# A change to a kernel

A Trainium2 kernel in Tile for eight cores. Each change is traced through the code before it is run; then its result is given, and at the end why.

## The inputs

From the reference program:

~~~python
D_MODEL = 2048
BATCH = 1
SEQ = 256
DEPTH = 2
GRID_W = 64
CTX_LEN = 256
N_MIXERS = 2
MIXER_MLA = 0
MIXER_FOURIER = 1
N_MLA_LAYERS = (DEPTH + 1) // 2
N_FNO_LAYERS = DEPTH // 2
N_HEADS = 16
Q_LORA = 512
KV_LORA = 512
QK_NOPE = 128
QK_ROPE = 64
V_DIM = 128
ROPE_BASE = 10000.0
Q_BLOCK = 128
SM_SCALE = (QK_NOPE + QK_ROPE) ** -0.5
FNO_GROUPS = 8
FNO_GROUP_DIM = D_MODEL // FNO_GROUPS
D_FF = 5632
CONV_W = 3
NORM_EPS = 1e-6
N_MOD = 6
kernel_name = "hybrid_mla_fnet_convffn_dit"
_drawn_inputs = setup_float32
def setup_float32(seed: int = 0) -> dict:
    key = jax.random.key(0)
    ks = jax.random.split(key, 20)
    nrm = jax.random.normal
    f32 = jnp.float32
    D = D_MODEL
    return {
        "x": nrm(ks[0], (BATCH, SEQ, D), f32),
        "c": nrm(ks[1], (BATCH, D), f32),
        "ctx": nrm(ks[2], (BATCH, CTX_LEN, D), f32),
        "c_ctx": nrm(ks[3], (D,), f32),
        "ada_w": nrm(ks[4], (DEPTH, D, N_MOD * D), f32) * D ** -0.5,
        "ada_b": nrm(ks[5], (DEPTH, N_MOD * D), f32) * 0.02,
        "norm1_g": 1.0 + 0.02 * nrm(ks[6], (DEPTH, D), f32),
        "norm2_g": 1.0 + 0.02 * nrm(ks[7], (DEPTH, D), f32),
        "mla_w_dqkv": nrm(ks[8], (N_MLA_LAYERS, D, Q_LORA + KV_LORA + QK_ROPE), f32) * D ** -0.5,
        "mla_q_norm_g": 1.0 + 0.02 * nrm(ks[9], (N_MLA_LAYERS, Q_LORA), f32),
        "mla_kv_norm_g": 1.0 + 0.02 * nrm(ks[10], (N_MLA_LAYERS, KV_LORA), f32),
        "mla_w_uq": nrm(ks[11], (N_MLA_LAYERS, Q_LORA, N_HEADS * (QK_NOPE + QK_ROPE)), f32) * Q_LORA ** -0.5,
        "mla_w_ukv": nrm(ks[12], (N_MLA_LAYERS, KV_LORA, N_HEADS * (QK_NOPE + V_DIM)), f32) * KV_LORA ** -0.5,
        "mla_w_o": nrm(ks[13], (N_MLA_LAYERS, N_HEADS * V_DIM, D), f32) * (N_HEADS * V_DIM) ** -0.5,
        "fno_w": nrm(ks[14], (N_FNO_LAYERS, D, D), f32) * D ** -0.5,
        "ffn_w_up": nrm(ks[15], (DEPTH, D, 2 * D_FF), f32) * D ** -0.5,
        "ffn_conv_w": nrm(ks[16], (DEPTH, CONV_W, 2 * D_FF), f32) * CONV_W ** -0.5,
        "ffn_conv_b": nrm(ks[17], (DEPTH, 2 * D_FF), f32) * 0.02,
        "ffn_w_down": nrm(ks[18], (DEPTH, D_FF, D), f32) * D_FF ** -0.5,
        "final_norm_g": 1.0 + 0.02 * nrm(ks[19], (D,), f32),
    }
def setup_float32(seed=0):
    import zlib
    import numpy as np
    out = dict(_drawn_inputs(seed))
    spreads = {}
    factors = {'norm1_g': 6.941,
     'norm2_g': 2.841,
     'mla_q_norm_g': 8.0,
     'mla_kv_norm_g': 8.0,
     'ffn_conv_b': 3.589,
     'final_norm_g': 2.922}
    for name, (base, spread) in spreads.items():
        noise = np.random.default_rng([zlib.crc32(name.encode()), seed]).standard_normal(out[name].shape)
        drawn = base * np.exp(spread * noise) if base else spread * noise
        out[name] = __import__('jax').numpy.asarray(drawn.astype(out[name].dtype))
    for name, factor in factors.items():
        out[name] = (out[name] * factor).astype(out[name].dtype)
    return out
def setup_inputs():
    return {k: jnp.asarray(v).astype(jnp.bfloat16) for k, v in setup_float32(0).items()}
~~~

## The kernel

This version passes the check below. Parts that the changes do not touch are left out, as marked.

~~~python
import numpy as np
import ml_dtypes
import contextlib
import concourse.bass as bass
import concourse.tile as tile
from concourse import mybir
BF = mybir.dt.bfloat16
F32 = mybir.dt.float32
F16 = mybir.dt.float16
ALU = mybir.AluOpType
ACTF = mybir.ActivationFunctionType
AX = mybir.AxisListType
DEP = mybir.DependencyInfo(mybir.DependencyClass.Sync, mybir.DependencyReason.DATA)
G8 = [list(range(8))]
A8 = ("core_a", "core_b", "hbm")
D = 2048
EPS = 1e-6
DFF = 5632
FF = DFF // 8
SM = 192 ** -0.5
CAP = 1100000
def input_shard_spec():
# ... lines 23 to 35 left out
def _tables():
# ... lines 37 to 58 left out
    C, S = np.cos(th) / 16.0, np.sin(th) / 16.0
# ... lines 60 to 64 left out
class _K:
    def __init__(self, tc, ins, outs):
        self.tc, self.nc, self.ins, self.outs = tc, tc.nc, ins, outs
        self.loads = []
        self.q = []
        self.pending = None
        self.ncoll = 0
    def load(self, out, in_):
        self.q.append((out, in_))
    def mark(self, name):
        self.q.append(name)
    def gate(self, ins, name):
        self.pending = ins
        self.pump(name)
    def pump(self, name):
        while True:
            e = self.q.pop(0)
            if isinstance(e, str):
                assert e == name, (e, name)
                return
            i = self.issue(*e)
            if self.pending is not None:
                self.tc.add_manual_dep(i.ins, self.pending.ins.name, DEP, reason="gate")
                self.pending = None
    def issue(self, out, in_):
# ... lines 90 to 94 left out
        for prev, m in reversed(self.loads):
            tot += m
            if tot > CAP:
                self.tc.add_manual_dep(i.ins, prev.ins.name, DEP, reason="window")
# ... lines 99 to 101 left out
    def coll(self, outs, sems):
        self.ncoll += 1
        return self.tc.collective(replica_groups=G8, shared_outs=outs, sems=sems)
    def run(self):
# ... lines 106 to 111 left out
        with contextlib.ExitStack() as st:
            P = lambda name, bufs=1: st.enter_context(tc.sbuf_pool(name=name, bufs=bufs))
# ... lines 114 to 118 left out
            ET = mybir.EngineType
            with tc.manual_schedule(engines={ET.PE, ET.Activation, ET.DVE, ET.Pool, ET.SP}):
                self.body(early_d, trig_d, late_d)
    def mm(self, shape=(128, 512), dt=F32):
        return self.psp.tile(list(shape), dt, name="mm", tag="mm")
    def sm(self, shape, dt=F32):
        return self.psm.tile(list(shape), dt, name="smt", tag="smt", bufs=2)
    def warm(self, n):
        ps = self.sm([128, 256])
        for _ in range(int(2 * n)):
            self.nc.tensor.matmul(ps[:], self.fill[:, 0:128], self.fill[:], start=True, stop=True)
    def body(self, early_d, trig_d, late_d):
        tc, nc, ins = self.tc, self.nc, self.ins
        cp, wp, tp = self.cp, self.wp, self.tp
        V, A, T, PL = nc.vector, nc.scalar, nc.tensor, nc.gpsimd
        T_ = lambda shape, dt, name, tag=None: cp.tile(list(shape), dt, name=name, tag=tag or name)
# ... lines 135 to 142 left out
        rc_ = T_([32, 128], BF, "rows_c")
        PL.dma_start(out=rc_[0:16, :], in_=ins["c"].rearrange("o (k p) -> (o k) p", p=128))
        PL.dma_start(out=rc_[16:32, :], in_=ins["c_ctx"].rearrange("(k p) -> k p", p=128))
        A.dma_start(out=early[:], in_=early_d[:, :])
        rows = T_([28, 128], BF, "rows")
        rowsB = T_([14, 128], BF, "rowsB")
        PL.dma_start(out=rows[0:4, :], in_=ins["norm1_g"].rearrange("l (t p) -> (l t) p", p=128))
        gpid = PL.partition_id()
        adab = ins["ada_b"].rearrange("l (m f) -> (l m) f", f=2048)
        for t in range(2):
            PL.dma_start(out=rows[4 + 12 * t : 16 + 12 * t, :],
                         in_=adab[:, t * 128 : t * 128 + 1920][:, bass.ds(gpid * 256, 128)])
        self.fill = early
# ... lines 156 to 158 left out
        pls = [wp.tile([128, 8, 192 + 64 * i], F16, name=f"pl{i}", tag=f"dnw{i}", bufs=1) for i in range(2)]
        rc1 = [wp.tile([128, 8, 192 + 64 * i], F16, name=f"rc1{i}", tag="dnw2" if i else "late", bufs=1) for i in range(2)]
        G = {}
        ada = {}
        def load_ada(l, m, halves=None, brk=None):
            if halves:
                hs_ = [wp.tile([128, 8, 256], BF, name="adah", tag=t, bufs=1) for t in halves]
                sl = lambda k: (hs_[k // 8], k % 8)
            else:
                w = wp.tile([128, 16, 256], BF, name="adaw", tag="adaw", bufs=3)
# ... lines 169 to 183 left out
        wdq = wp.tile([128, 2, 1152], BF, name="wdq", tag="wdq", bufs=1)
# ... lines 185 to 188 left out
        wuq = wp.tile([128, 4, 512], BF, name="wuq")
        usrc = ins["mla_w_uq"].rearrange("o (t p) n -> p (o t) n", p=128)
        self.load(wuq[:, :, 0:384], usrc)
        wukv = wp.tile([128, 4, 512], BF, name="wukv", tag="wukv", bufs=1)
# ... lines 193 to 203 left out
        def load_col(w, src):
            for q in range(4):
                self.load(w[:, q * 4 : q * 4 + 4, :], src[:, q * 4 : q * 4 + 4, :])
        load_ada(0, 2)
        wo = wp.tile([128, 16, 256], BF, name="wo", tag="wo", bufs=1)
        wsrc = ins["mla_w_o"].rearrange("o (t p) n -> p (o t) n", p=128)
        load_ada(0, 4)
        for q in range(4):
            self.load(wo[:, q * 4 : q * 4 + 4, :], wsrc[:, q * 4 : q * 4 + 4, :])
        up, dn = {}, {}
        dnt = wp.tile([128, 2048], BF, name="dnt")
        def load_up(l, g, marks={}):
            c0, n, vo = ((0, 256, 256), (256, 448, 512))[g]
            w = wp.tile([128, 16, vo + n], BF, name=f"up{g}", tag=f"up{g}", bufs=1)
# ... lines 218 to 220 left out
            for t in range(2):
                for r0, h in [(r0, h) for r0 in range(0, 8, m) for h in range(2)] if g or not t else [(r0, h) for h in range(2) for r0 in (0, 4)]:
# ... lines 223 to 231 left out
                        else:
                            self.load(wv[:, t, r0 : r0 + m, h * vo : h * vo + n], src)
            up[l, g] = w
        def load_dn(l):
            src = ins["ffn_w_down"][l]
            ws = []
            for jj in range(3):
                w = wp.tile([128, 2 if jj < 2 else 1, 2048], BF, name="dnw", tag=f"dnw{jj}", bufs=1)
# ... lines 240 to 252 left out
        ones32 = T_([128, 128], F32, "ones32")
        PL.memset(ones32[:], 1.0)
        sst = T_([128, 4], F32, "sst")
        xsq = T_([128, 4, 256], BF, "xsq", "pT0")
        ssp = T_([128, 8], BF, "ssp")
        ssx = T_([128, 8, 8], BF, "ssx")
        for i in (2, 3, 0, 1):
            A.activation(xsq[:, i, :], xtok[:, i // 2, i % 2, :], ACTF.Square, accum_out=sst[:, i : i + 1])
        cps = self.sm([128, 32], BF)
        T.transpose(cps[:], rc_[:, :], ident[0:32, 0:32])
        cs = T_([128, 16, 2], F16, "cs")
# ... lines 264 to 268 left out
        with self.coll([ssx[:]], 1) as cc:
            inc = cc.remote_dma_broadcast_einops(ssx[:], ssp[:], remote_sem=cc.sems[0], repeat="R p f -> S p R f")
            PL.dma_start(out=rowsB[4:8, :], in_=ins["mla_q_norm_g"].rearrange("l (t p) -> (l t) p", p=128))
            PL.dma_start(out=rowsB[8:12, :], in_=ins["mla_kv_norm_g"].rearrange("l (t p) -> (l t) p", p=128))
            PL.dma_start(out=rowsB[0:4, :], in_=ins["norm2_g"].rearrange("l (t p) -> (l t) p", p=128))
            PL.dma_start(out=rowsB[12:14, :], in_=ins["final_norm_g"].rearrange("(t p) -> t p", p=128))
            sel = T_([128, 2, 32], BF, "sel")
            PL.dma_start(out=sel[:], in_=self.sel_d[:, bass.ds(gpid * 64, 64)].rearrange("p (s i) -> p s i", s=2))
            cc.wait_inc(cc.sems[0], inc, acquire=[ssx[:]])
        vec = T_([128, 28], F32, "vec")
# ... lines 279 to 287 left out
        def gemv_mm(l, m, both=False):
            w = ada[l, m]
            n = 2 if both else 1
            ps = self.sm([128, 2, 2])
            for t in range(2):
                for k in range(16):
                    T.matmul(ps[:, t, 0:n], w(k, t), cs[:, k, 0:n],
                             start=k == 0, stop=k == 15)
            gps[l, m] = ps
        def gemv_part(l, m, ks):
            w = ada[l, m]
            if ks[0] == 0:
                gps[l, m] = self.sm([128, 2, 2])
            for t in range(2):
                for k in ks:
                    T.matmul(gps[l, m][:, t, 0:1], w(k, t), cs[:, k, 0:1],
                             start=k == 0 and t == 0, stop=k == 15 and t == 1)
        def gemv_add(l, m, both=False, out=None):
            ps = gps[l, m]
            o = out if out is not None else T_([128, 2, 2], F32, f"mod{l}{m}")
            b = adabv[:, l, m, :]
            if both:
                V.tensor_tensor(o[:], ps[:], b.unsqueeze(2).broadcast_to([128, 2, 2]), ALU.add)
            else:
                V.tensor_tensor(o[:, :, 0], ps[:, :, 0], b, ALU.add)
            mods[l, m] = o
            return o
        def gemv(l, m, both=False, out=None):
            gemv_mm(l, m, both)
            return gemv_add(l, m, both, out)
        def gvec(l, m, g, name, both=False, k=float(D) ** 0.5):
            o = mods[l, m]
            r = T_([128, 2, 2], F32, name)
            gs = T_([128, 2], F32, name + "s")
            V.tensor_scalar(gs[:], g, k, None, ALU.mult)
            for t in range(2):
                n = 2 if both else 1
                V.tensor_scalar(r[:, t, 0:n], o[:, t, 0:n], 1.0, gs[:, t : t + 1], ALU.add, ALU.mult)
            return r
        xps_ = []
        for g in (1, 0):
            xp = self.mm([128, 2, 256], BF)
            for s in range(2):
                for t in range(2):
                    T.transpose(xp[:, t, s * 128 : (s + 1) * 128], xtok[:, g, s, t * 128 : (t + 1) * 128], ident)
            xps_.append(xp)
        gps[0, 1] = self.sm([128, 2, 2])
        for q in range(4):
            for t in range(2):
# ... lines 337 to 341 left out
            if q == 2:
                vps = self.mm([128, 28], BF)
                T.transpose(vps[:], rows[:, :], ident[0:28, 0:28])
                V.tensor_copy(vec[:], vps[:])
# ... lines 346 to 353 left out
        with self.coll([r[:] for r in rc1] + [bpr[:]], 3) as cc:
            def wkv(t, c0):
                return wdq[:, t, c0 : c0 + 128]
            def dq(i, k):
                ev = A.copy if i else V.tensor_copy
                pl = pls[i]
                if k == 0:
                    ps = self.mm([128, 2, 256])
                    for j2 in range(2):
                        j = 2 * i + j2
# ... lines 364 to 368 left out
                else:
                    ps = self.mm()
                    c0 = 512 + (2 * i + k - 1) * 128
                    for t in range(2):
# ... lines 373 to 379 left out
            V.tensor_scalar(r1l[:], sstot[:], 1.0 / D, EPS, ALU.mult, ALU.add)
            PL.tensor_copy(wdq[:, :, 1088:1152], wdq[:, :, 1024:1088])
            PL.tensor_tensor(r1t[:], r1l[:], mhalf[:], ALU.pow)
            incs = []
            for k in range(4):
# ... lines 385 to 399 left out
            def send1(i):
                incs.append(cc.remote_dma_broadcast_einops(rc1[i][:], pls[i][:], remote_sem=cc.sems[i],
                                                           rearrange="R p S f -> S p R f"))
# ... lines 403 to 409 left out
            V.tensor_copy(xT[:], xps_[0][:])
            psB = self.sm([128, 14])
            for j in range(4):
                for t in range(2):
# ... lines 414 to 426 left out
            inc0, inc = incs
            psRB = self.mm([128, 160])
            for s in range(2):
                T.matmul(psRB[:], ones32[:], dgr[:, s, 0:5, :], start=s == 0, stop=s == 1)
            rb1 = T_([128, 5, 32], F32, "rb1", "pT0")
            V.tensor_copy(rb1[:], psRB[:].rearrange("p (c i) -> p c i", i=32))
            psE = self.sm([96, 1])
            for s in range(2):
                T.matmul(psE[:], dgr[:, s, 5:8, :], ones32[:, 0:1], start=s == 0, stop=s == 1)
# ... lines 436 to 438 left out
            for h in range(2):
                qrz[h] = T_([128, 256], F16, f"qrz{h}")
                PL.memset(qrz[h][:], 0.0)
            PL.memset(act[64:128, 5, :], 0.0)
            PL.tensor_copy(wuq[:, :, 384:512].rearrange("p j (h f) -> p j h f", h=2),
                           wuq[:, :, 0:384].rearrange("p j (h f) -> p j h f", h=2)[:, :, :, 128:192])
            cvr = T_([8, 1408], BF, "cvr", "S0")
            for (nm, r0, n) in (("ffn_conv_w", 0, 6), ("ffn_conv_b", 6, 2)):
                src = ins[nm]
                src = src.rearrange("l k (h f) -> (l k) h f", h=2) if n == 6 else src.rearrange("l (h f) -> l h f", h=2)
                PL.dma_start(out=cvr[r0 : r0 + n, 0:1280].rearrange("a (h f) -> a h f", h=2),
                             in_=src[:, :, bass.ds(gpid * FF, 640)])
                PL.dma_start(out=cvr[r0 : r0 + n, 1280:1408].rearrange("a (h f) -> a h f", h=2),
                             in_=src[:, :, bass.ds(gpid * FF + 640, 64)])
            cc.wait_inc(cc.sems[0], inc0, acquire=[rc1[0][:]])
            cc.wait_inc(cc.sems[2], incb, acquire=[bpr[:]])
            cc.wait_inc(cc.sems[1], inc, acquire=[rc1[1][:]])
        for i in range(2):
            PL.tensor_tensor(trig[:, i * 256 : (i + 1) * 256].rearrange("p (a b) -> p a b", a=4),
                             trig_c[:, i, 0:4].unsqueeze(2).broadcast_to([128, 4, 64]),
                             trig_c[:, i, 4:68].unsqueeze(1).broadcast_to([128, 4, 64]), ALU.mult)
# ... lines 460 to 466 left out
        late = wp.tile([128, 1536], BF, name="late", tag="late", bufs=1)
        self.load(late[:, 0:512], late_d[:, :])
        fno = wp.tile([128, 16, 256], BF, name="fno", tag="wo", bufs=1)
# ... lines 470 to 479 left out
        rck = wp.tile([128, 8, 320], F16, name="rck", tag="up1", bufs=1)
        with self.coll([rcq[:], rck[:]], 2) as cc:
            vps = self.sm([128, 14], BF)
            T.transpose(vps[:], rowsB[:, :], ident[0:14, 0:14])
            V.tensor_copy(vecB[:], vps[:])
# ... lines 485 to 497 left out
            V.tensor_tensor(brb[:, 384:448].rearrange("p (g i) -> p g i", g=2),
                            bs[:, 12:14].unsqueeze(2).broadcast_to([128, 2, 32]), rb1[:, 3:5, :], ALU.mult)
            psA = [self.mm([128, 192 + 64 * i]) for i in range(2)]
            def rowsum(i):
                for r in range(8):
                    T.matmul(psA[i][:], ident, rc1[i][:, r, :], start=r == 0, stop=False)
            def rowshift(i):
                T.matmul(psA[i][:], ident, brb[:, 192 * i : 448 if i else 192], start=False, stop=True)
                A.activation(csq[:, i * 192 : (i + 1) * 192], psA[i][:, 0:192], ACTF.Square)
            def colgain(i):
                V.tensor_tensor(cg[:, i * 6 : i * 6 + 6, :], psA[i][:, 0:192].rearrange("p (a i) -> p a i", i=32),
                                gg[:, i * 2 : i * 2 + 2, :].rearrange("p j g -> p (j g)").unsqueeze(2).broadcast_to([128, 6, 32]),
                                ALU.mult)
# ... lines 511 to 514 left out
            colgain(0)
            psC = self.sm([96, 1])
            for j in range(4):
                T.matmul(psC[:], csq[:, j * 96 : (j + 1) * 96], ones[:, 0:1], start=j == 0, stop=j == 3)
# ... lines 519 to 523 left out
            A.activation(dum[:, 1:2], dum[:, 2:3], ACTF.Exp)
            psK = self.sm([128, 32])
            T.matmul(psK[:], rotT, krx[:], start=True, stop=True)
            colgain(1)
            V.reciprocal(r2[:], r2l[:])
            dg2 = T_([96, 96], F32, "dg2")
            V.tensor_scalar(dg2[:], ident[0:96, 0:96], r2[:], None, ALU.mult)
            psR = self.mm([128, 96])
            T.matmul(psR[:], ones32[0:96, :], dg2[:], start=True, stop=True)
            V.tensor_tensor(m2k[:, 256:288], psA[1][:, 192:224], rb1[:, 0, :], ALU.mult)
# ... lines 534 to 544 left out
            inck = cc.remote_dma_broadcast_einops(rck[:], m2k[:], remote_sem=cc.sems[1], repeat="R p f -> S p R f")
            PL.memset(dnt[64:128, :], 0.0)
            self.warm(6.5)
            gemv_mm(0, 2)
# ... lines 549 to 552 left out
            qn = {}
            qps = self.mm([128, 256])
            for j in range(4):
                T.matmul(qps[:], wuq[:, j, 384:512], cq(j), start=j == 0, stop=j == 3)
            qr = T_([128, 256], F16, "qr")
            A.activation(qr[:], qps[:], ACTF.Copy, scale=SM)
            def qproj(h):
                ps = self.mm([128, 256])
                for j in range(4):
                    T.matmul(ps[:], wuq[:, j, h * 192 : h * 192 + 128], cq(j), start=j == 0, stop=j == 3)
                qn[h] = T_([128, 256], F16, f"qn{h}")
                A.activation(qn[h][:], ps[:], ACTF.Copy, scale=SM)
            qproj(0)
            rot_ps = self.sm([128, 256])
            T.matmul(rot_ps[:], rotT, qr[:], start=True, stop=True)
            t1 = tp.tile([128, 256], F32, name="t1", tag="a0", bufs=3)
            t2 = tp.tile([128, 256], F32, name="t2", tag="a1", bufs=2)
# ... lines 570 to 578 left out
        def conv_mm():
            cvv = T_([128, 11, 8], F32, "cvv")
            cvp = self.sm([128, 11, 8], BF)
            for ct in range(11):
                o = 1280 if ct == 10 else (ct % 2) * 640 + (ct // 2) * 128
                T.transpose(cvp[:, ct, :], cvr[:, o : o + 128], ident[0:8, 0:8])
            cvp_.append((cvv, cvp))
        def conv_ev():
            cvv, cvp = cvp_[0]
            V.tensor_copy(cvv[:], cvp[:])
            self.cw = lambda l, k, ct: cvv[:, ct, l * 3 + k : l * 3 + k + 1]
            self.cb = lambda l, ct: cvv[:, ct, 6 + l : 7 + l]
            for l in range(2):
                csum[l] = T_([128, 11], F32, f"csum{l}")
                V.tensor_reduce(csum[l][:], cvv[:, :, l * 3 : l * 3 + 3], AX.X, ALU.add)
        csum = {}
        rope = rck[:, :, 256:320]
        ckvc = T_([128, 4, 8, 64], F16, "ckvc", "S1")
        for j in range(4):
            PL.tensor_copy(ckvc[:, j, :, :], rck[:, :, j * 64 : j * 64 + 64])
        ckv = lambda j: rck[:, :, j * 64 : j * 64 + 64]
        kn = {}
        def kproj(h):
            ps = self.mm()
            for j in range(4):
                T.matmul(ps[:], wukv[:, j, h * 256 : h * 256 + 128], ckv(j), start=j == 0, stop=j == 3)
            kn[h] = T_([128, 512], F16, f"kn{h}")
            A.copy(kn[h][:], ps[:])
        kproj(0)
        kproj(1)
        vt = T_([128, 4, 256], BF, "vt", "xtok")
        vr = lambda j: wukv[:, j, :].rearrange("p (h f) -> p h f", h=2)[:, :, 128:256]
        oall = [T_([128, 8, 256], BF, f"oall{h}", f"A{h}") for h in range(2)]
        om = [T_([128, 256], BF, f"om{h}") for h in range(2)]
        blocks = [(h, qt) for h in range(2) for qt in range(2)]
        pTs = [T_([128, 4, 256], BF, f"pTt{h}", f"pT{h}") for h in range(2)]
        pss, nms, ps_, dgs, pts = {}, {}, {}, {}, {}
        def scores(b):
            h, qt = b
            ps = self.mm()
            qs = slice(qt * 128, (qt + 1) * 128)
            T.matmul(ps[:], qn[h][:, qs], kn[h][:], start=True, stop=False)
            T.matmul(ps[:], qrz[h][:, qs], rope, start=False, stop=True)
            pss[b] = ps
        def soft1(b):
            nm = tp.tile([128, 1], F32, name="nm", bufs=4)
            V.tensor_reduce(nm[:], pss[b][:], AX.X, ALU.max, negate=True)
            p = tp.tile([128, 512], BF, name="p", bufs=4)
            su = tp.tile([128, 1], F32, name="su", bufs=4)
            A.activation(p[:], pss[b][:], ACTF.Exp, bias=nm[:], accum_out=su[:])
            ps_[b], nms[b] = p, su
        def soft2(b):
            ri = tp.tile([128, 1], F32, name="ri", bufs=4)
            V.reciprocal(ri[:], nms[b][:])
            dgs[b] = tp.tile([128, 128], BF, name="dg", bufs=4)
            PL.tensor_scalar(dgs[b][:], ident, ri[:], None, ALU.mult)
        def soft3(b):
            pt = self.mm([128, 4, 128])
            for kt in range(4):
                T.matmul(pt[:, kt, :], ps_[b][:, kt * 128 : (kt + 1) * 128], dgs[b][:], start=True, stop=True)
            pts[b] = pt
        def soft4(b):
            h, qt = b
            qs = slice(qt * 128, (qt + 1) * 128)
            (A.copy if qt else V.tensor_copy)(pTs[h][:, :, qs], pts[b][:])
        def vproj(kp):
            ps = self.mm([128, 2, 256])
            for k2 in range(2):
                kt = kp * 2 + k2
                for j in range(4):
                    T.matmul(ps[:, k2, :], ckvc[:, j, 2 * kt : 2 * kt + 2, :], vr(j),
                             start=j == 0, stop=j == 3)
            return ps
        def recv_bufs(l):
            return ([T_([128, 8, 258], BF, f"h2r{l}{t}", f"{'BA'[l]}{t}") for t in range(2)], T_([128, 8, 2], BF, f"ssr{l}"))
        h2bufs = {0: recv_bufs(0)}
        astack = contextlib.ExitStack()
        cc = acc = astack.enter_context(self.coll([o[:] for o in oall] + [r[:] for r in h2bufs[0][0]] + [h2bufs[0][1][:]], 5))
        for i, b in enumerate(blocks):
            scores(b)
            soft1(b)
            if i > 1:
                soft2(blocks[i - 2])
        soft2((1, 0))
        def pv(h):
            ops = self.mm([128, 256])
            for kt in range(4):
                T.matmul(ops[:], vt[:, kt, h * 128 : (h + 1) * 128], pTs[h][:, kt, :], start=kt == 0, stop=kt == 3)
            last = (A.copy if h else V.tensor_copy)(om[h][:], ops[:])
            if h:
                self.gate(last, 'e')
            return cc.remote_dma_broadcast_einops(oall[h][:], om[h][:], remote_sem=cc.sems[h],
                                                  repeat="R p f -> S p R f")
        v0 = vproj(0)
        V.tensor_copy(vt[:, 0:2, :], v0[:])
        soft2((1, 1))
        v1 = vproj(1)
        A.copy(vt[:, 2:4, :], v1[:])
        for b in blocks:
            soft3(b)
            soft4(b)
        pv(0)
        inc = pv(1)
        self.warm(2.5)
        gemv(0, 4)
        G2 = gvec(0, 4, n2g(0), "G2_0")
        gemv(0, 3)
        for h in range(2):
            cc.wait_inc(cc.sems[h], inc, acquire=[oall[h][:]])
        A.activation(dum[:, 3:4], dum[:, 2:3], ACTF.Silu)
        def colproj(w, src, pp, done, mid=None):
            for h in range(2):
                for t in range(2):
                    for r in range(8):
                        T.matmul(pp[t][:], w[:, 2 * r + h, t * 128 : (t + 1) * 128], src[h][:, r, :],
                                 start=h == 0 and r == 0, stop=h == 1 and r == 7)
                    if mid:
                        mid(h, t)
                    if h:
                        done(t)
        cw_ = lambda *a: self.cw(*a)
        cb_ = lambda *a: self.cb(*a)
        def ssq_tok(sq):
            ps = self.sm([128, 2])
            for s in range(2):
                for t in range(2):
                    T.matmul(ps[:, s : s + 1], sq[:, t, s * 128 : (s + 1) * 128], ones[:, 0:1],
                             start=t == 0, stop=t == 1)
            return ps
        def rstd_tok(view, name, root=False):
            tot = T_([128, 2], F32, name + "t")
            V.tensor_reduce(tot[:], view.rearrange("p r s -> p s r"), AX.X, ALU.add)
            r = T_([128, 2], F32, name)
            if root:
                V.reciprocal(r[:], tot[:])
                A.activation(r[:], r[:], ACTF.Sqrt)
                return r
            tote = T_([128, 2], F32, name + "e")
            V.tensor_scalar(tote[:], tot[:], D * EPS, None, ALU.add)
            PL.tensor_tensor(r[:], tote[:], mhalf[:, 0:2], ALU.pow)
            return r
        def ffn(l, proj, g1, res, x, Gm, gate, out, gap1, gap2, gap3, post, late_gate=None, tail=None, stack=None, cc=None):
            pay = [T_([128, 258], BF, f"h2p{l}{t}") for t in range(2)]
            for t in range(2):
                V.memset(pay[t][:, 257:258], 0.0)
            rcv, ssr_ = h2bufs[l]
            rG = T_([128, 2, 256], F32, f"rG{l}", "pT0")
            gG = T_([128, 2, 1], F32, f"gG{l}")
            V.tensor_tensor(gG[:], g1[:, :, 0:1], Gm[:, :, 0:1], ALU.mult)
            for t in range(2):
                V.tensor_scalar(rG[:, t, :], res(t), Gm[:, t, 0:1], None, ALU.mult)
            def shift():
                for t in range(2):
                    V.tensor_copy(pay[t][:, 256:257], mods[l, 3][:, t, 0:1])
            if l == 0:
                shift()
            ssy = T_([128, 2], BF, f"ssy{l}")
            sq = tp.tile([128, 2, 256], BF, name="sqx", tag="sqx")
            with contextlib.ExitStack() as own:
                own, sems = stack, (range(2, 5), range(5, 8))[l]
                pp = [self.mm([128, 256]) for _ in range(2)]
                incs = []
                def done(t):
                    V.scalar_tensor_tensor(pay[t][:, 0:256], pp[t][:], gG[:, t, :], rG[:, t, :], ALU.mult, ALU.add)
                    if l == 1 and t == 0:
                        gemv_part(1, 3, range(12, 16))
                        gemv_add(1, 3)
                        shift()
                    incs.append(cc.remote_dma_broadcast_einops(rcv[t][:], pay[t][:], remote_sem=cc.sems[sems[t]],
                                                               repeat="R p f -> S p R f"))
                    V.scalar_tensor_tensor(x[:, t, :], pp[t][:], g1[:, t, 0:1], res(t), ALU.mult, ALU.add)
                    A.activation(sq[:, t, :], x[:, t, :], ACTF.Square)
                proj(pp, done)
                inc = incs[0]
                self.warm(2)
                ps = ssq_tok(sq)
                self.gate(V.tensor_copy(ssy[:], ps[:]), 'fj'[l])
                inc2 = cc.remote_dma_broadcast_einops(ssr_[:], ssy[:], remote_sem=cc.sems[sems[2]], repeat="R p f -> S p R f")
                for t in range(2):
                    cc.wait_inc(cc.sems[sems[t]], inc, acquire=[rcv[t][:]])
                cc.wait_inc(cc.sems[sems[2]], inc2, acquire=[ssr_[:]])
                own.close()
            for f in gap1:
                f()
            if tail:
                for t in range(2):
                    V.tensor_scalar(xF[:, t, :], x[:, t, :], fg[:, t : t + 1], None, ALU.mult)
            rt = rstd_tok(ssr_[:], f"rf{l}")
            dgf = T_([128, 2, 2, 128], BF, f"dgf{l}", "dgf")
            for s in range(2):
                V.tensor_scalar(dgf[:, 0, s, :], ident, rt[:, s : s + 1], None, ALU.mult)
            for s in range(2):
                V.scalar_tensor_tensor(dgf[:, 1, s, :], ident, rt[:, s : s + 1], dgf[:, 0, s, :], ALU.mult, ALU.subtract)
            sv, ups = {}, {}
            def up_mm(cts, t):
                cts = cts if isinstance(cts, (list, range)) else [cts]
                if t == 0:
                    for ct in cts:
                        ups[ct] = self.mm([128, 257])
                m = (8, 2, 4)[(len(cts) > 1) + (cts[0] == 0 and len(cts) > 1)]
                for r0 in range(0, 8, m):
                    for ct in cts:
                        g, o = (0, (ct % 2) * 256 + (ct // 2) * 128) if ct < 4 else (1, 384 if ct == 10 else (ct % 2) * 512 + (ct // 2 - 2) * 128)
                        for r in range(r0, r0 + m):
                            T.matmul(ups[ct][:], up[l, g][:, 2 * r + t, o : o + 128], rcv[t][:, r, 0:257],
                                     start=t == 0 and r == 0, stop=t == 1 and r == 7)
            up_mm([0, 2, 1, 3], 0)
            up_mm(0, 1)
            rps = self.sm([128, 256])
            for i in range(2):
                T.matmul(rps[:], ones[:], dgf[:, i, :, :].rearrange("p s f -> p (s f)"), start=i == 0, stop=i == 1)
            rb = T_([128, 256], F32, f"rb{l}", "kn1")
            A.copy(rb[:], rps[:])
            st, m0s, a1s = {}, {}, {}
            def conv1(ct):
                ps = ups[ct]
                v = tp.tile([128, 258], F32, name="vt_", bufs=3)
                V.tensor_tensor(v[:, 1:257], ps[:, 0:256], rb[:], ALU.mult)
                V.tensor_scalar(v[:, 0:258:257], ps[:, 256:257].broadcast_to([128, 2]), -1.0, None, ALU.mult)
                bb = tp.tile([128, 1], F32, name="bb", bufs=4)
                V.scalar_tensor_tensor(bb[:], ps[:, 256:257], csum[l][:, ct : ct + 1], cb_(l, ct), ALU.mult, ALU.add)
                a0 = tp.tile([128, 256], F32, name="a0", tag="a0", bufs=3)
                A.activation(a0[:], v[:, 1:257], ACTF.Identity, scale=cw_(l, 1, ct), bias=bb[:])
                if ct < 10:
                    m0s[ct] = tp.tile([128, 256], F32, name="m0", bufs=2)
                    A.activation(m0s[ct][:], v[:, 0:256], ACTF.Copy, scale=cw_(l, 0, ct))
                st[ct] = (v, a0)
            def convp(ct):
                if ct < 10:
                    a1s[ct] = tp.tile([128, 256], F32, name="a1", tag="a1", bufs=2)
                    PL.tensor_tensor(a1s[ct][:], st[ct][1][:], m0s[ct][:], ALU.add)
            def conv2(ct):
                v, a0 = st[ct]
                if ct < 10:
                    a1 = a1s[ct]
                else:
                    a1 = tp.tile([128, 256], F32, name="a1", tag="a1", bufs=2)
                    V.scalar_tensor_tensor(a1[:], v[:, 0:256], cw_(l, 0, ct), a0[:], ALU.mult, ALU.add)
                a2 = tp.tile([128, 256], BF, name="a2", bufs=5)
                V.scalar_tensor_tensor(a2[:], v[:, 2:258], cw_(l, 2, ct), a1[:], ALU.mult, ALU.add)
                sv[ct] = a2
                if ct == 10:
                    sg = tp.tile([64, 256], BF, name="sgt", bufs=1)
                    A.activation(sg[:], a2[64:128, :], ACTF.Silu)
                    sv["g", ct] = sg
                elif ct % 2:
                    sg = tp.tile([128, 256], BF, name="sg", bufs=2)
                    A.activation(sg[:], a2[:], ACTF.Silu)
                    sv["g", ct] = sg
            def conv3(ct):
                if ct == 10:
                    V.tensor_tensor(act[0:64, 5, :], sv[10][0:64, :], sv["g", ct][:], ALU.mult)
                elif ct % 2:
                    V.tensor_tensor(act[:, ct // 2, :], sv[ct - 1][:], sv["g", ct][:], ALU.mult)
            for ct in range(11):
                if ct == 5:
                    PL.tensor_copy(up[l, 1][:, :, 448:512], up[l, 1][:, :, 896:960])
                if ct == 4:
                    up_mm(range(4, 9), 0)
                    up_mm(9, 0)
                    up_mm([4, 5], 1)
                elif ct and ct != 5:
                    up_mm(ct, 1)
                if ct == 9:
                    up_mm(10, 0)
                conv1(ct)
                if ct > 0:
                    convp(ct - 1)
                if ct > 1:
                    conv2(ct - 2)
                if ct > 2:
                    conv3(ct - 3)
            conv2(9)
            conv2(10)
            conv3(9)
            conv3(10)
            yp = T_([128, 8, 256], BF, f"yp{l}0", "S0")
            if l == 0:
                yb = wp.tile([128, 16, 960], BF, name="yrb", tag="up1", bufs=1)
                yb = yb[:].rearrange("p a b -> p (a b)")
                yr, yr1 = (yb[:, i * 2048 : i * 2048 + 2048] for i in range(2))
                yr = yr.rearrange("p (r f) -> p r f", r=8)
                yr1 = yr1.rearrange("p (u r f) -> p u r f", u=2, r=8)
            else:
                yr = T_([128, 8, 256], BF, f"yr{l}0", "B0")[:]
                yr1 = T_([128, 2, 8, 128], BF, f"yr{l}1", "B1")[:]
            yp1 = T_([128, 2, 8, 128], BF, f"yp{l}1", "S1")
            parts = [(yp[:], yr)] + [(yp1[:, u, :, :], yr1[:, u, :, :]) for u in range(2)]
            Wd = dn[l]
            sums = {}
            SL = ((0, slice(0, 256)), (1, slice(0, 128)), (1, slice(128, 256)))
            def ysum_mm(i, s=None):
                sl = SL[i][1]
                cs_ = slice(s * 128, s * 128 + 128) if s is not None else slice(0, sl.stop - sl.start)
                ps = self.mm([128, cs_.stop - cs_.start])
                for r in range(8):
                    T.matmul(ps[:], ident, parts[i][1][:, r, cs_], start=r == 0, stop=r == 7)
                sums[i, s] = (SL[i][0], cs_ if s is not None else sl, ps)
            def ysum_ev(i, s=None):
                t, sl, ps = sums[i, s]
                V.scalar_tensor_tensor(out[:, t, sl], ps[:], gate[:, t, 0:1], x[:, t, sl], ALU.mult, ALU.add)
                post(t, sl)
            def ysum(i, s=None):
                ysum_mm(i, s)
                ysum_ev(i, s)
            with contextlib.ExitStack() as ystack:
                if tail:
                    cc = ystack.enter_context(self.coll([p[1] for p in parts] + tail.outs, 9))
                else:
                    cc = ystack.enter_context(self.coll([p[1] for p in parts] + late_outs(), 9))
                    self.fcc, self.fstack = cc, ystack.pop_all()
                dps, incs = {}, []
                def send(i):
                    incs.append(cc.remote_dma_broadcast_einops(parts[i][1], parts[i][0], remote_sem=cc.sems[i],
                                                               rearrange="R p S f -> S p R f"))
                def down_mm(t, s2, js):
                    if js[0] == 0:
                        dps[s2] = self.mm([128, 2, 256])
                    ps = dps[s2]
                    for q in range(2):
                        f0 = (s2 * 2 + q) * 256 + t * 128
                        for j in js:
                            T.matmul(ps[:, q, :], Wd[j][:, f0 : f0 + 128], act[:, j, :],
                                     start=j == 0 and q == 0, stop=j == 5 and q == 1)
                for js in ((0, 1, 2), (3,)):
                    for s2 in range(4):
                        down_mm(0, s2, js)
                if tail:
                    A.activation(dum[:, 1:2], dum[:, 2:3], ACTF.Sqrt)
                for s2 in range(4):
                    down_mm(0, s2, (4, 5))
                    (V.tensor_copy if s2 % 2 else A.copy)(yp[:, s2 * 2 : s2 * 2 + 2, :], dps[s2][:])
                send(0)
                for u in range(2):
                    if u:
                        cc.wait_inc(cc.sems[0], incs[0], acquire=[parts[0][1]])
                        y00 = T_([128, 128], F32, f"y00{l}", "y00")
                        V.tensor_reduce(y00[:], parts[0][1][:, :, 0:128].rearrange("p r f -> p f r"), AX.X, ALU.add)
                        sums[0, 0] = (0, slice(0, 128), y00)
                    for i, (q0, n) in enumerate(((0, 4), (4, 2), (6, 2)) if u else ((0, 4), (4, 4))):
                        ps = self.mm([128, n, 128])
                        for q in range(n):
                            f0 = (q0 + q) * 256 + 128
                            for j in range(6):
                                T.matmul(ps[:, q, :], Wd[j][:, f0 : f0 + 128], act[:, j, u * 128 : (u + 1) * 128],
                                         start=j == 0, stop=j == 5)
                        last = (A.copy if i == 1 or u else V.tensor_copy)(yp1[:, u, q0 : q0 + n, :], ps[:])
                    send(1 + u)
                    if l == 0 and u == 0:
                        lv = late[:, 0:1024].rearrange("p (t k b) -> p t k b", t=2, b=2)
                        PL.tensor_copy(lv[:, 1, :, 0], lv[:, 0, :, 0])
                        PL.tensor_scalar(lv[:, 1, :, 1], lv[:, 0, :, 1], -1.0, None, ALU.mult)
                    elif l == 0:
                        PL.tensor_scalar(late[:, 1024:1536].rearrange("p (t n) -> p t n", t=2),
                                         late[:, 0:1024].rearrange("p (t n) -> p t n", t=2)[:, :, 256:512], -1.0, None, ALU.mult)
                if l == 0:
                    self.gate(last, 'g')
                if tail:
                    late_gate()
                    ysum_ev(0, 0)
                    tail.gf()
                    cc.wait_inc(cc.sems[1], incs[1], acquire=[parts[1][1]])
                    ysum_mm(1)
                    ysum_ev(1)
                    tail.xg(sums[1, None])
                    ysum_mm(0, 1)
                    tail.xg(sums[0, 0])
                    tail.prep(1)
                    tail.ssq(cc, 0)
                    tail.send(cc, 1)
                    tail.prep(0)
                    tail.send(cc, 0)
                    cc.wait_inc(cc.sems[2], incs[2], acquire=[parts[2][1]])
                    ysum_mm(2)
                    tail.xg(sums[0, 1])
                    ysum_ev(0, 1)
                    tail.prep(2)
                    tail.send(cc, 2)
                    ysum_ev(2)
                    tail.xg(sums[2, None])
                    tail.rt1(cc, 0)
                    tail.rt2(0)
                    tps = tail.tr(3)
                    ps = tail.ssq_mm(1)
                    tail.ssq_ev(cc, 1, ps)
                    tail.ev3(tps)
                    tail.send(cc, 3)
                    tail.finish(cc)
                    return
                late_gate()
                ysum_ev(0, 0)
                ysum(0, 1)
                for f in gap2:
                    f()
                cc.wait_inc(cc.sems[1], incs[1], acquire=[parts[1][1]])
                ysum(1)
                for f in gap3:
                    f()
                cc.wait_inc(cc.sems[2], incs[2], acquire=[parts[2][1]])
            ysum(2)
        x1 = T_([128, 2, 256], F32, "x1")
        x2 = T_([128, 2, 256], F32, "x2")
        sspay = T_([128, 2], BF, "sspay")
        ssr = T_([128, 8, 2], BF, "ssr")
        fall = []
        def late_outs():
            fall.extend(T_([128, 8, 256], BF, f"fall{t}", f"B{t}") for t in range(2))
            h2bufs[1] = recv_bufs(1)
            return [ssr[:]] + [f[:] for f in fall] + [r[:] for r in h2bufs[1][0]] + [h2bufs[1][1][:]]
        def mod1(m, g=None):
            def f():
                gemv(1, m)
                if g is not None:
                    G[m] = gvec(1, m, g, f"G{m}b")
            return f
        gemv5 = T_([128, 2, 2], F32, "mod05")
        hf = T_([128, 2, 256], BF, "hf", "dgf")
        shf = T_([128, 2], BF, "shf")
        sqf = tp.tile([128, 2, 256], BF, name="sqx", tag="sqx")
        def hf_ev(t):
            return V.tensor_scalar(hf[:, t, :], x2[:, t, :], G[1][:, t, 0:1], None, ALU.mult)
        def post0(t, sl):
            A.activation(sqf[:, t, sl], x2[:, t, sl], ACTF.Square)
        ffn(0, lambda *a: colproj(wo, oall, *a), mods[0, 2], lambda t: xT[:, t, :], x1, G2, gemv5, x2,
            [lambda: (conv_mm(), conv_ev())], [mod1(1, n1g(1)), lambda: hf_ev(0)], [], post0, lambda: gemv(0, 5, out=gemv5), None, astack, acc)
        self.gate(hf_ev(1), 'h')
        fcc, fstack = self.fcc, self.fstack
        cc = fcc
        A.activation(dum[:, 1:2], dum[:, 2:3], ACTF.Sqrt)
        self.warm(2.5)
        ps = ssq_tok(sqf)
        V.tensor_scalar(sspay[:], ps[:], D * EPS / 8, None, ALU.add)
        inc = cc.remote_dma_broadcast_einops(ssr[:], sspay[:], remote_sem=cc.sems[8], repeat="R p f -> S p R f")
        cc.wait_inc(cc.sems[8], inc, acquire=[ssr[:]])
        csd = late[:, 0:1024].rearrange("p (t n) -> p t n", t=2)
        nsn = late[:, 1024:1536].rearrange("p (t n) -> p t n", t=2)
        dps = []
        for s in range(2):
            ps = self.mm()
            for t in range(2):
                T.matmul(ps[:], hf[:, t, s * 128 : (s + 1) * 128], csd[:, t, :], start=t == 0, stop=t == 1)
            dps.append(ps)
        gemv_mm(1, 0)
        rtf = rstd_tok(ssr[:], "rtf", True)
        tv2 = lambda ap, t: ap.rearrange("p (c n) -> p c n", c=2)[:, :, t * 128 : (t + 1) * 128]
        abt = [T_([128, 2, 2, 128], BF, f"ab{t}", ("hs", "xtok")[t]) for t in range(2)]
        for t in range(2):
            V.tensor_scalar(abt[t][:, 1, :, :], tv2(dps[1][:], t), rtf[:, 1:2], None, ALU.mult)
            A.activation(abt[t][:, 0, :, :], tv2(dps[0][:], t), ACTF.Copy, scale=rtf[:, 0:1])
        gemv_add(1, 0)
        V.tensor_scalar(shf[:], mods[1, 0][:, :, 0], 16.0, None, ALU.mult)
        fm = [T_([128, 256], BF, f"fm{t}") for t in range(2)]
        for t in range(2):
            ps = self.mm([128, 256])
            for s in range(2):
                T.matmul(ps[:], abt[t][:, s, 0, :], csd[:, s, 0:256], start=s == 0, stop=False)
# ... lines 1035 to 1057 left out
        sqe = tp.tile([128, 2, 256], BF, name="sqx", tag="sqx")
        gF = T_([128, 2], F32, "gF")
        xF = T_([128, 2, 256], F32, "xF", "pT1")
        def tail_prep():
            gemv(1, 5, out=mod15)
        def post1(t, sl):
            A.activation(sqe[:, t, sl], x4[:, t, sl], ACTF.Square)
        fsp = [T_([128, 2], BF, f"fsp{s}") for s in range(2)]
        fsr = [T_([128, 8, 2], BF, f"fsr{s}") for s in range(2)]
        PC = ((0, 0), (0, 1), (1, 0), (1, 1))
        fp = [T_([128, 128], BF, f"fpay{i}", (None, "om0", "om1", "fm0")[i]) for i in range(4)]
        frA = wp.tile([128, 2, 8, 128], BF, name="frA", tag="wo", bufs=1)
        fr = [frA[:, 0, :, :], frA[:, 1, :, :]]
        fr += [wp.tile([128, 8, 128], BF, name=f"frcv{t}", tag=t, bufs=1)[:] for t in ("late", "wuq")]
# ... lines 1072 to 1075 left out
        class Tail:
            outs = [f[:] for f in fsr] + fr
            def xg(_, e):
                t, sl, ps = e
                V.scalar_tensor_tensor(xg[:, t, sl], ps[:], gF[:, t : t + 1], xF[:, t, sl], ALU.mult, ALU.add)
            def gf(_):
                V.tensor_tensor(gF[:], mod15[:, :, 0], fg[:], ALU.mult)
            def tr(_, i):
                s, t = PC[i]
                tps = self.mm([128, 128], BF)
                T.transpose(tps[:], xg[:, t, s * 128 : s * 128 + 128], ident)
                return tps
            def prep(self_, i):
                A.copy(fp[i][:], self_.tr(i)[:])
            def ev3(_, tps):
                V.tensor_copy(fp[3][:], tps[:])
            def send(_, cc, i):
                fin[i] = cc.remote_dma_broadcast_einops(fr[i], fp[i][:], remote_sem=cc.sems[3 + i], repeat="R p f -> S p R f")
            def ssq_mm(_, s):
                ps = self.sm([128, 1])
                for t in range(2):
                    T.matmul(ps[:], sqe[:, t, s * 128 : (s + 1) * 128], ones[:, 0:1], start=t == 0, stop=t == 1)
                return ps
            def ssq_ev(_, cc, s, ps):
                V.tensor_scalar(fsp[s][:, 0:1], ps[:], D * EPS / 8, None, ALU.add)
                fin[4 + s] = cc.remote_dma_broadcast_einops(fsr[s][:], fsp[s][:], remote_sem=cc.sems[7 + s], repeat="R p f -> S p R f")
            def ssq(self_, cc, s):
                self_.ssq_ev(cc, s, self_.ssq_mm(s))
            def rt1(_, cc, s):
                cc.wait_inc(cc.sems[7 + s], fin[4 + s], acquire=[fsr[s][:]])
                self.tot = T_([128, 1], F32, f"rtlt{s}")
                V.tensor_reduce(self.tot[:], fsr[s][:], AX.XY, ALU.add)
            def rt2(_, s):
                rts[s] = T_([128, 1], F32, f"rtl{s}")
                V.reciprocal(rts[s][:], self.tot[:])
                A.activation(rts[s][:], rts[s][:], ACTF.Sqrt)
            def finish(self_, cc):
                ots = [[T_([128, 4, 256], BF, f"ot{s}{c}", f"{'SA'[c]}{s}") for c in range(2)] for s in range(2)]
                def scale(i, c, act=False):
                    s, t = PC[i]
                    o, f = ots[s][c][:, :, t * 128 : t * 128 + 128], fr[i][:, 4 * c : 4 * c + 4, :]
                    if act:
                        A.activation(o, f, ACTF.Copy, scale=rts[s][:])
                    else:
                        V.tensor_scalar(o, f, rts[s][:], None, ALU.mult)
                def store(s, c):
                    (A if s and c else nc.sync).dma_start(out=od[:, s, 4 * c : 4 * c + 4, :], in_=ots[s][c][:])
                def wait(i):
                    cc.wait_inc(cc.sems[3 + i], fin[i], acquire=[fr[i]])
# ... lines 1125 to 1141 left out
        def shift_part(h, t):
            if (h, t) in ((0, 1), (1, 0)):
                gemv_part(1, 3, range(8, 12) if h else range(8))
        ffn(1, lambda *a: colproj(fno, fall, *a, shift_part), mods[1, 2], lambda t: x2[:, t, :], x3, G[4], mod15, x4,
            [], [], [], post1, tail_prep, Tail(), fstack, fcc)
def kernel(tc: tile.TileContext, ins: dict, outs: list) -> None:
    _K(tc, ins, outs).run()
~~~

## The check

Each version is built for the chip and then run in the instruction-level simulator with its race detector on. The run must end, and the outputs must be finite and agree with the reference within bounds. A version can fail by a data race, a semaphore race, a deadlock, NaN or inf, wrong values, a read of memory that it has not written, or a refusal by the build. The simulator fills memory that was never written with NaN and refuses most reads of bytes that still belong to an earlier tile. Tile gives a tile its slot at its first write; tiles of one tag take their slots in the order in which the code first writes them, while other ready work may be reordered; a deadlock over slots is found when the kernel is built.

## Change 1, to the kernel above

~~~diff
--- before.py
+++ after.py
@@ -774,7 +774,7 @@
                 cts = cts if isinstance(cts, (list, range)) else [cts]
                 if t == 0:
                     for ct in cts:
-                        ups[ct] = self.mm([128, 257])
+                        ups[ct] = (self.sm if ct == 10 else self.mm)([128, 257])
                 m = (8, 2, 4)[(len(cts) > 1) + (cts[0] == 0 and len(cts) > 1)]
                 for r0 in range(0, 8, m):
                     for ct in cts:
@@ -831,16 +831,16 @@
                 elif ct % 2:
                     V.tensor_tensor(act[:, ct // 2, :], sv[ct - 1][:], sv["g", ct][:], ALU.mult)
             for ct in range(11):
-                if ct == 5:
-                    PL.tensor_copy(up[l, 1][:, :, 448:512], up[l, 1][:, :, 896:960])
+                if ct in (4, 5):
+                    uv = up[l, 1][:].rearrange("p (r t) n -> p t r n", t=2)[:, ct - 4]
+                    PL.tensor_copy(uv[:, :, 448:512], uv[:, :, 896:960])
                 if ct == 4:
                     up_mm(range(4, 9), 0)
                     up_mm(9, 0)
+                    up_mm(10, 0)
                     up_mm([4, 5], 1)
                 elif ct and ct != 5:
                     up_mm(ct, 1)
-                if ct == 9:
-                    up_mm(10, 0)
                 conv1(ct)
                 if ct > 0:
                     convp(ct - 1)
~~~

### Trace

1. Hunks.
   - Hunk 1: in `up_mm`, the tile for `ct == 10` comes from `self.sm` (tag `smt`, `bufs=2`) instead of `self.mm`, shape [128, 257] F32.
   - Hunk 2a: the single Pool copy at `ct == 5` into columns 448:512 of `up[l, 1]` becomes two, at `ct` 4 and 5, each over a strided view of the 16 rows.
   - Hunk 2b: `up_mm(10, 0)` moves from `ct == 9` to `ct == 4`, between `up_mm(9, 0)` and `up_mm([4, 5], 1)`.

2. Who writes the bytes that ct 10 reads? For `ct == 10`, `o = 384`, so the weights are columns 384:512 of row `2 * r + t`. Group 1 has n = 448 and vo = 512, hence width 960. Columns 384:448 are loaded, and 448:512 come only from the Pool copy of 896:960.
   - The view `"p (r t) n -> p t r n", t=2` indexed by `ct - 4` gives rows 2r at ct 4 and rows 2r+1 at ct 5.
   - `up_mm(10, 0)` at ct 4 reads rows 0, 2, ..., 14, written by the copy at the top of that same trip.
   - `up_mm(10, 1)` at ct 10 reads rows 1, 3, ..., 15, written at ct 5.
   - All 16 rows are covered before their reads, and Tile orders each read behind its write.

3. Is the copy's source loaded at ct 4? The queued loads enter the program through `gate`/`pump`. The last gate before the loop is the `'fj'[l]` one on `ssy`, and no gate lies between ct 4 and ct 5. So the loads traced before the old ct 5 copy are also traced before the ct 4 copy. The bodies of `load_up` and `issue` are partly left out, but moving up one trip crosses no pump.

4. Does the copy overwrite anything in use? The other group 1 reads start at: ct 4 at 0, ct 5 at 512, ct 6 at 128, ct 7 at 640, ct 8 at 256, ct 9 at 768. They end at 384 or at 896, so neither 448:512 nor 896:960 is touched. Only ct 10 reads the patched columns. A conservative dependency on the tile would only make the ct 5 copy follow `up_mm([4, 5], 1)`, which is earlier on PE.

5. Can Pool and PE wait on each other?
   - At ct 4, PE's `up_mm(10, 0)` waits for Pool's first copy. Ahead of that copy on Pool is `convp(2)` from ct 3, needing `conv1(2)` and hence `up_mm(2, 1)`, earlier on PE.
   - The `a1` slot for `convp(2)` (bufs=2) needs the release of `a1s[0]`, read by `conv2(0)` at trip 2.
   - `convp(3)` follows the copy and needs only `st[3]` and `m0s[3]`, made by `conv1(3)` in trip 3.
   - The second copy at ct 5 precedes `convp(4)` and waits on loads and at most on earlier matmuls. Every edge points backward, so no cycle forms.

6. The `smt` slots. In `ffn`, before the loop come `warm(2)`, the `ssq_tok` tile (copied to `ssy`), for l = 0 `cvp` (copied by `conv_ev`), and then `rps` (copied to `rb`). For l = 1, `gps[1, 3]` is finished by `gemv_add(1, 3)` in `done(0)`. At ct 4 the only recent `smt` tile is `rps`, whose reader `A.copy(rb[:], rps[:])` is already ahead in the code. `ups[10]` then holds one slot until `conv1(10)`. Does the loop take another? `conv1` to `conv3` allocate none in PSUM, and the down projection uses `mm`. The next `smt` request is in `late_gate` (`gemv(0, 5)` or `gemv(1, 5)`), after `conv1(10)`. No slot deadlock.

7. The `mm` slots. Trip 4 holds tiles 4 to 9, six of them, as before, while ct 10 now adds none. The four `dps` tiles follow the `conv1` releases. The `mm` demand falls by one tile.

8. Bank and accumulation. 257 fp32 is 1028 bytes, within a 2 KiB bank, and PSUM slots are padded to a bank, so the jump from 1024 to 1028 bytes neither straddles nor shares one. The group opens at ct 4 (`start` at t=0, r=0) and closes at ct 10 (`stop` at t=1, r=7). The Trainium skill's PSUM page says a first matmul clears written-bits over its own bank and quadrants only. The matmuls in between go to `mm` banks, so the partial sum survives.

9. Operand legality. Pool copies bf16 SBUF to SBUF, shape [128, 8, 64], with partitions in dim 0 and row steps inside the partition. `rcv[0]` was acquired before the loop. `conv1(10)` still reads one PSUM operand per Vector instruction, `ups[10]`, after both halves.

10. Weighing. The riskiest new access is the early read of columns 448:512 at ct 4, closed by the even-row copy `uv[:, :, 448:512]` at the head of the trip. Next is the long-held `smt` slot, closed by the absence of any other `smt` allocation until `late_gate`. No fault was found; the forecast is that the version passes.

Verdict before the run: it passes the check (chance of passing: 91 in 100).

### Result

The version passed the check.

## Why change 1 passed

A near version read memory that it had not written, or went out of bounds:

~~~text
concourse.bass_interp.WorkerFailure: Worker process crashed during simulation: 1 (exit code 1), 2 (exit code 1), 3 (exit code 1), 4 (exit code 1), 5 (exit code 1), 6 (exit code 1), 7 (exit code 1), 8 (exit code 1)
Worker 1 raised RuntimeError: Attempt to read data for sbuf tensor up1_435 (id: 61) accessed memory that's potentially conflicting with
- rck_456 (line 480, id: 82)
(The other workers' errors are in this exception's `raised`, and on stderr.)
~~~

From that version to this one:

~~~diff
--- before.py
+++ after.py
@@ -832,6 +832,7 @@
                     V.tensor_tensor(act[:, ct // 2, :], sv[ct - 1][:], sv["g", ct][:], ALU.mult)
             for ct in range(11):
-                if ct == 5:
-                    PL.tensor_copy(up[l, 1][:, :, 448:512], up[l, 1][:, :, 896:960])
+                if ct in (4, 5):
+                    uv = up[l, 1][:].rearrange("p (r t) n -> p t r n", t=2)[:, ct - 4]
+                    PL.tensor_copy(uv[:, :, 448:512], uv[:, :, 896:960])
                 if ct == 4:
                     up_mm(range(4, 9), 0)
~~~

The riskiest place is the hoisted `up_mm(10, 0)`. With `o = 384` it reads columns 384:512 of rows `2 * r`, and the loads fill only 0:448 and 512:960. Columns 448:512 come from Pool's copy of 896:960.

The line that keeps it right is `if ct in (4, 5):` with `[:, ct - 4]`. The even rows are copied at the head of trip 4, before `up_mm(10, 0)`; the odd rows at trip 5, before `up_mm(10, 1)` at trip 10. The deciding rule comes from the code and the stated check: for most reads, a matmul's read of its weights here among them, bytes must be written under the tile's own name before the read.

The near version differs only in those lines, so it already had the hoist but kept the single copy at `ct == 5`, after the read. In the original, the copy at trip 5 preceded the read at trip 9.

The message names `up1_435` and `rck_456`, which share tag `up1`. `rck` fills 8 × 320 × 2 = 5120 bytes per partition; row 0's gap is bytes 896 to 1024 and row 2's 4736 to 4864, both inside it. The message names no instruction; by elimination the reader is the `up_mm(10, 0)` matmul with l = 0, since the kernel before the change, with the same loads and the same other reads of this tile, passed. What such stale reads would do on a chip was not run.

The trace in hindsight. Step 2 decided it: the even-row copy precedes the hoisted read, which is exactly what the near version lacks.

Step 5 has one false phrase: `convp(3)` "needs only `st[3]` and `m0s[3]`". It also needs an `a1` slot (`bufs=2`), freed from `a1s[1]` by `conv2(1)` in trip 3; that edge still points backward.

Step 3 rests partly on the left-out bodies of `load_up` and `issue`. Step 7 does not need the pool size, which is not printed, because it compares with the kernel before, which passed; its last sentence holds for the number of `mm` tiles taken, while the peak of six in trip 4 is unchanged.

The pass settles the open doubts for the simulator: the loads behind the trip 4 copy, the `smt` slot held from trip 4 to trip 10, and the absence of a deadlock.

To carry over. When a matmul is hoisted over a loop trip, list every column it reads and find the writer of each under that tile's name, including gap columns filled by an on-chip copy rather than by the loads; the copy for those rows must move ahead of it.
